# A change to a kernel

A Trainium2 kernel in raw Bass. Each change is traced through the code before it is run; then its result is given, and at the end why.

## The inputs

From the reference program:

~~~python
D_MODEL = 1024
BATCH = 1
SEQ = 1024
DEPTH = 1
DEC_BATCH = 8
DEC_SEQ = 4
PAST_LEN = 8192
PAGE_SIZE = 128
D_RG = D_MODEL
RG_BLOCKS = 8
RG_BLOCK_W = D_RG // RG_BLOCKS
RG_C = 8.0
CONV_W = 4
D_SSD = D_MODEL
SSD_HEAD_DIM = 64
SSD_HEADS = D_SSD // SSD_HEAD_DIM
SSD_GROUPS = 2
SSD_STATE = 128
SSD_CHUNK = 128
D_SSD_CONV = D_SSD + 2 * SSD_GROUPS * SSD_STATE
D_XA = D_MODEL
MEM_HEADS = 4
MEM_HEAD_DIM = D_XA // MEM_HEADS
N_MEM = 256
D_MIX = D_RG + D_SSD + D_XA
IN_SIZES = (D_RG, D_RG, D_SSD_CONV, D_SSD, SSD_HEADS, D_XA, D_XA)
D_IN = sum(IN_SIZES)
DEEPNORM_ALPHA = (2 * DEPTH) ** 0.25
DEEPNORM_BETA = (8 * DEPTH) ** -0.25
LN_EPS = 1e-5
RMS_EPS = 1e-5
kernel_name = 'hymba_style_rglru_ssd_memxattn_step'
~~~

The reference program's inputs, by name, type and shape:

~~~text
x_prompt: float32 [1, 1024, 1024]
x_sample: float32 [8, 4, 1024]
mem_prompt: float32 [1, 256, 1024]
state_rg_conv: float32 [1, 8, 3, 1024]
state_rg_h: float32 [1, 8, 1024]
state_ssd_conv: float32 [1, 8, 3, 1536]
state_ssd_h: float32 [1, 8, 16, 64, 128]
cache_mem_k: float32 [1, 8, 256, 4, 256]
cache_mem_v: float32 [1, 8, 256, 4, 256]
w_in: float32 [1, 1024, 6672]
rg_conv_w: float32 [1, 4, 1024]
rg_conv_b: float32 [1, 1024]
w_rg_a: float32 [1, 8, 128, 128]
b_rg_a: float32 [1, 1024]
w_rg_i: float32 [1, 8, 128, 128]
b_rg_i: float32 [1, 1024]
rg_lambda: float32 [1, 1024]
ssd_conv_w: float32 [1, 4, 1536]
ssd_conv_b: float32 [1, 1536]
ssd_dt_bias: float32 [1, 16]
ssd_a_log: float32 [1, 16]
ssd_d: float32 [1, 16]
ssd_norm_g: float32 [1, 1024]
w_mem_k: float32 [1, 1024, 1024]
w_mem_v: float32 [1, 1024, 1024]
w_out: float32 [1, 3072, 1024]
ln_g: float32 [1, 1024]
ln_b: float32 [1, 1024]
~~~

## The kernel

This version passes the check below. Parts that the changes do not touch are left out, as marked.

~~~python
from contextlib import ExitStack
import concourse.bass as bass
from concourse import mybir
import numpy as np
F32 = mybir.dt.float32
F32R = mybir.dt.float32r
ALU = mybir.AluOpType
ACT = mybir.ActivationFunctionType
AX = mybir.AxisListType
P = 128
D = 1024
NT = D // P
SEQ, NB, DS = 1024, 8, 4
ST = NB * DS
T = SEQ + ST
# ... lines 16 to 21 left out
NG, HG, HD, NS = 2, 8, 64, 128
NH = NG * HG
Q = 128
NC = SEQ // Q
# ... lines 26 to 32 left out
STEPS = 2 * NC + NG
# ... lines 34 to 59 left out
IN_SHAPES = dict(
# ... lines 61 to 64 left out
    c_ident=(P, P), c_mask=(P, P), c_smask=(ST, ST), c_sel=(P, NH), c_keep=(NH, Q + ST), c_batch=(3 * ST, NB),
# ... lines 66 to 83 left out
def hybrid_step(nc, A, O):
    with ExitStack() as top:
        def sem(name):
            return top.enter_context(nc.semaphore(name))
# ... lines 88 to 102 left out
        mix = sb(top, "mix", [P, NT, T])
# ... lines 104 to 113 left out
        s_cp = sb(top, "s_cp", [P, NT, 2])
        z_0s = sb(top, "z_0s", [P, ST])
# ... lines 116 to 126 left out
        s_bat = sb(cg, "s_bat", [3 * ST, NB])
        s_maskr = sb(cg, "s_maskr", [P, P], F32R)
        s_smaskr = sb(cg, "s_smaskr", [ST, ST], F32R)
# ... lines 130 to 150 left out
        with ExitStack() as c:
# ... lines 152 to 154 left out
            d_keep = sb(c, "d_keep", [NH, Q + ST])
# ... lines 156 to 161 left out
            d_c2 = sb(c, "d_c2", [ST, ST])
# ... lines 163 to 166 left out
        with ExitStack() as cs:
# ... lines 168 to 171 left out
            k_EA = sb(cs, "k_EA", [P, 2, 4, Q])
            k_sk = sb(cs, "k_sk", [P, 2, 4, Q])
            k_bt = sb(cs, "k_bt", [P, 2, Q])
            e_EA = sb(cs, "e_EA", [P, NG, 4, ST])
            e_bt = sb(cs, "e_bt", [ST, NG, NS])
# ... lines 177 to 185 left out
            e_bm = sb(cs, "e_bm", [3 * ST, 2, NS], F32R)
            e_y = sb(cs, "e_y", [P, 2, 4, DS])
        e_h = wraw[:, 0:2, :]
        e_xd = wraw[0:ST, 2, :].rearrange("p (g h d) -> p g h d", g=NG, h=HG)
        free = (U_Z + AHEAD) % SLOTS
        e_xd3 = whi[0:3 * ST, free, :].rearrange("p (g c) -> p g c", g=NG)
        e_bt3 = wlo[0:3 * ST, free, 0:NG * NS].rearrange("p (g n) -> p g n", g=NG)
        cg.close()
        with ExitStack() as cx:
# ... lines 195 to 208 left out
            with ExitStack() as c:
                a_pt = sb(c, "a_pt", [P, NT, Q])
                x_pad = sb(c, "x_pad", [P, NT * T - 4 * D - NT * Q])
                b_q = sb(c, "b_q", [P, NT, NB * (ST + DS)])
# ... lines 213 to 220 left out
                b_g = sb(c, "b_g", [P, NT, ST])
# ... lines 222 to 262 left out
        k_seg, k_bcast = sem("k_seg"), sem("k_bcast")
        k_y, k_st = sem("k_y"), sem("k_st")
        k_exp, k_ea = sem("k_exp"), sem("k_ea")
        k_zero = sem("k_zero")
        d_low, rows_out, chunk_in, k_fill, k_rows = sem("d_low"), sem("rows_out"), sem("chunk_in"), sem("k_fill"), sem("k_rows")
        k_btc, k_skip, k_out = sem("k_btc"), sem("k_skip"), sem("k_out")
        e_yd, e_ya = sem("e_yd"), sem("e_ya")
        k_xt, k_m = sem("k_xt"), sem("k_m")
        k_yd, k_hd = sem("k_yd"), sem("k_hd")
        k_dec, k_hm = sem("k_dec"), sem("k_hm")
        e_hi, e_lo = sem("e_hi"), sem("e_lo")
        e_b, e_hm = sem("e_b"), sem("e_hm")
        e_st, e_hd = sem("e_st"), sem("e_hd")
# ... lines 276 to 332 left out
        def ln_pieces(i):
            each = NT // LN_PIECES[i]
            return [(sum(LN_PIECES[:i]) + p, slice(each * p, each * p + each)) for p in range(LN_PIECES[i])]
        def pair(u):
            return slice(2 * (u % 2), 2 * (u % 2) + 2), 3 + u % 2, 7 if u % 2 else 2, u % 2
        def gate_bank(c, w):
            return w if c == 1 else 6 + w
        def third(n):
            ob, c = n // 3 % NT, n % 3
            return slice(CW * c, CW * c + CW), ob
        def conv_parts(k):
            return (slice(0, CV),) if k < XBC - 1 else (slice(0, 2 * CW), slice(2 * CW, CV))
        def step_decays(e):
            L = k_L[:, e % 2]
            return L if e >= 2 else L[0:ST].rearrange("p h i -> p (h i)")[:, 0:HG * ST].rearrange("p (h i) -> p h i", h=HG)
        def step_shape(e):
            return (ST, NC) if e < 2 else (Q, (e - 2) // 2)
        block = top.enter_context(nc.Block())
        @block.sync
        def _(sp):
# ... lines 353 to 359 left out
            sp.dma_start(mix[:, 0, :], A["xT"][:, 0, :]).then_inc(x_in[0], 16)
            load_units(1)
            for k in range(1, NT):
                sp.dma_start(mix[:, k, :], A["xT"][:, k, :]).then_inc(x_in[k], 16)
# ... lines 364 to 368 left out
            for dst, src in ((d_w[:], A["w_dt"].rearrange("p k h -> p (k h)")), (d_hp[:, 0:2], A["head_par"]),
                             (s_cp[:], A["chan_par"]), (s_bat[:], A["c_batch"]), (c_par[:], A["ssd_par"]),
# ... lines 371 to 418 left out
            sp.wait_ge(k_seg, STEPS)
            sp.dma_start(m_raw[:], A["memT"]).then_inc(m_in, 16)
            sp.wait_ge(k_hd, 2 * NC)
            sp.dma_start(O["h_prompt"], k_h[:]).then_inc(stored, 16)
            enter_after(sp, "K")
            for i in range(2):
                sp.wait_ge(hs_out[i], 16 * NB // 2)
            load_units(U_OSSD + AHEAD)
            sp.wait_ge(kt_evac, NT)
            sp.dma_start(O["mem_kT"], kT[:]).then_inc(stored, 16)
            sp.wait_ge(v_evac, 2)
            sp.dma_start(O["mem_v"], vm[:]).then_inc(stored, 16)
            load_units(U_Q + AHEAD)
            enter_after(sp, "O1")
            def load_cache(n):
                if n >= 2:
                    sp.wait_ge(b_used, n - 1)
                src = A["cache_k"][n] if n < NB else A["cache_v"][n - NB]
                sp.dma_start(b_kv[:, n % 2, :], src.rearrange("p a c -> p (a c)")).then_inc(b_in[n % 2], 16)
            load_cache(0)
            load_cache(1)
            load_units(U_XG + AHEAD)
            for n in range(2, NB + 2):
                load_cache(n)
            for k in range(NT - 2):
                load_units(U_XG + AHEAD + k + 2)
                load_cache(NB + 2 + k)
            load_units(UNITS)
            for i, (c0, w) in enumerate(LN_COLS):
                for n, obs in ln_pieces(i):
                    sp.wait_ge(ln_y, n + 1)
                    sp.dma_start(O["y"][:, obs, c0:c0 + w], o_res[:, obs, c0:c0 + w]).then_inc(y_out, 16)
            sp.wait_ge(stored, 96)
            sp.wait_ge(y_out, 16 * sum(LN_PIECES))
        @block.gpsimd
        def _(pool):
            def lo_units(a, b):
                for n in range(a, b):
                    if n in lo_by_dve:
                        continue
                    pool.wait_ge(hi_done, n + 1)
                    nc.gpsimd.tensor_tensor(lo_of(n), wraw[:, n % RAW, :], hi_of(n).bitcast(F32),
                                            ALU.subtract).then_inc(lo_done, 1)
            nc.gpsimd.memset(ones[:], 1.0).then_inc(const_set, 1)
            nc.gpsimd.memset(eps[:], EPS).then_inc(const_set, 1)
            nc.gpsimd.memset(s_acs[:].bitcast(F32), 0.0).then_inc(const_set, 1)
            lo_units(0, U_ORG + AHEAD)
            enter_after(pool, "R")
            nc.gpsimd.memset(d_ts[:], 0.0).then_inc(d_zero, 1)
            lo_units(U_ORG + AHEAD, U_Z + AHEAD)
            gtt = nc.gpsimd.tensor_tensor
            def decayed_x(e):
                q, tt = step_shape(e)
                g = e % 2
                pool.wait_ge(k_xt, e + 1)
                if e >= 4:
                    pool.wait_ge(k_st, e - 3)
                gtt(k_xd[:, g] if e >= 2 else e_xd[:, g], k_xs[0:q, g],
                    s_tok[0:q, tt, 32 + HG * g:32 + HG * g + HG].unsqueeze(2).to_broadcast([q, HG, HD]),
                    ALU.mult).then_inc(k_dec, 1)
            def decay_state(h, col, g, done):
                hv = h.rearrange("p (h d) -> p h d", h=HG)
                gtt(hv, hv, s_dec[:, col, HG * g:HG * g + HG].unsqueeze(2).to_broadcast([P, HG, HD]),
                    ALU.mult).then_inc(done, 1)
            def decay_prompt_state(e):
                g = e % 2
                pool.wait_ge(k_y, e + 1)
                pool.wait_ge(*((k_hd, e - 3) if e >= 4 else (k_zero, 1)))
                decay_state(k_h[:, 512 * g:512 * g + 512], (e - 2) // 2, g, k_hm)
            def add_sample_y(e):
                b, g = (e - 2) // 2, e % 2
                pool.wait_ge(e_yd, e - 1)
                if b == 0:
                    pool.wait_ge(k_yd, g + 1)
                y = mix[:, 4 * g:4 * g + 4, SEQ + DS * b:SEQ + DS * (b + 1)]
                gtt(y, y, e_y[:, e % 2], ALU.add).then_inc(e_ya, 1)
            def add_skip(e):
                g, tt = e % 2, (e - 2) // 2
                pool.wait_ge(k_skip, e - 1)
                pool.wait_ge(k_yd, e + 1)
                gtt(mix[:, 4 * g:4 * g + 4, tt * P:tt * P + Q], k_EA[:, e % 2], k_sk[:, e % 2], ALU.add).then_inc(k_out, 1)
# ... lines 500 to 514 stand in the diff
                decayed_x(e)
                if e >= 2:
# ... lines 517 to 522 stand in the diff
            for k in range(NT):
                lo_units(U_Z + 3 * k + 1 if k else U_Z + AHEAD, U_Z + 3 * k + (2 if k else 4))
                if k % 4 and k < NT - 1:
                    pool.wait_ge(z_sqd, k + 1)
                    if k % 4 > 1:
                        pool.wait_ge(z_ssd, k - 1 - k // 4)
                    nc.gpsimd.tensor_tensor(z_ss[:, k // 4, :], z_ss[:, k // 4, :], z_sq[:], ALU.add).then_inc(z_ssd, 1)
                if k:
                    lo_units(U_Z + 3 * k + 2, U_Z + 3 * k + 4)
            lo_units(U_OSSD + 1, UNITS)
            for i, (c0, w) in enumerate(LN_COLS):
                for ob in range(1, NT - (i == LN_LAST)):
                    pool.wait_ge(out_added, 6 * NT + NT * i + ob + 1)
                    if ob > 1:
                        pool.wait_ge(ln_acc, (NT - 1) * i + ob - 1)
                    gtt(o_acc[:, i, 0:w], o_acc[:, i, 0:w] if ob > 1 else o_res[:, 0, c0:c0 + w], o_res[:, ob, c0:c0 + w],
                        ALU.add).then_inc(ln_acc, 1)
        @block.tensor
        def _(pe):
            mm = nc.tensor.matmul
            def split_product(out, lh, ll, rh, rl, first, last):
                mm(out, lh, rh, start=first, stop=False)
                mm(out, lh, rl, start=False, stop=False)
                return mm(out, ll, rh, start=False, stop=last)
            def project(j, wh, wl, m, bank_free, beside=lambda i: None):
                def product(c, k):
                    cols = slice(CW * c, CW * c + CW)
                    return split_product(bank[0:m, 3 * (j % 2) + c, 0:CW], wh[:, k * m:(k + 1) * m],
                                         wl[:, k * m:(k + 1) * m], xh[:, k, cols], xl[:, k, cols],
                                         k == 0, k == NT - 1)
                if j == J_RG:
                    thirds = [(bank[:, c, 0:CW], slice(CW * c, CW * c + CW)) for c in range(3)]
                    pe.wait_ge(hi_done, 1)
                    for k in range(NT):
                        w = slice(k * P, (k + 1) * P)
                        pe.wait_ge(x_hi, k + 1)
                        for out, cols in thirds:
                            mm(out, wh[:, w], xh[:, k, cols], start=k == 0, stop=False)
                        pe.wait_ge(x_lo, k + 1)
                        for out, cols in thirds:
                            mm(out, wh[:, w], xl[:, k, cols], start=False, stop=False)
                        if k == 0:
                            pe.wait_ge(*split_ready(0))
                        for out, cols in thirds:
                            last = mm(out, wl[:, w], xh[:, k, cols], start=False, stop=k == NT - 1)
                            if k == NT - 1:
                                last.then_inc(proj_ready, 1)
                    return
                for c in range(3):
                    bank_free(c)
                    for k in range(NT):
                        last = product(c, k)
                        if k < NT - 1:
                            beside(c * NT + k)
                    last.then_inc(proj_ready, 1)
                    beside(c * NT + NT - 1)
            def project_unit(j, n, bank_free, beside=lambda i: None):
                if j != J_RG:
                    pe.wait_ge(*split_ready(n))
                project(j, whi[:, n % SLOTS, :], wlo[:, n % SLOTS, :], P, bank_free, beside)
            def project_all(j, n, tiles, freed, before, phase, first_free):
                for k in range(tiles):
                    if k == 1:
                        enter_after(pe, phase)
                    def bank_free(c):
                        if k == 0:
                            pe.wait_ge(*first_free(3 * ((j + k) % 2) + c))
                        if k >= 2:
                            pe.wait_ge(freed, before + 3 * (k - 2) + c + 1)
                    project_unit(j + k, n + k, bank_free)
            def out_project(s, base, wide, first_free, after_step=lambda n: None):
                def product(ob, c, k):
                    cols, w, u = slice(CW * c, CW * c + CW), slice(k * P, (k + 1) * P), (base + ob) % SLOTS
                    return split_product(bank[:, 3 * ((ob + 1) % 2) + c, 0:CW], whi[:, u, w], wlo[:, u, w],
                                         o_mh[s][:, mix_tile(s, k), cols], ml[:, k, cols], k == 0, k == NT - 1)
                for k in range(NT):
                    pe.wait_ge(mix_lo, NT * s + k + 1)
                    for ob in range(wide):
                        if k == 0:
                            pe.wait_ge(*split_ready(base + ob))
# ... lines 603 to 621 left out
            def out_normalised(turn_samples):
                def product(i, ob, k):
                    n, (c0, w), wc = NT * i + ob, LN_COLS[i], slice(k * P, (k + 1) * P)
# ... lines 625 to 676 left out
            for i in range(NT):
# ... lines 678 to 689 left out
                for c in range(3):
                    cols = slice(K1 + c * (CV // 3), K1 + (c + 1) * (CV // 3))
# ... lines 692 to 727 left out
            def before_scan(e):
                q, tt = step_shape(e)
                g = e % 2
                tk = slice(tt * P, tt * P + q)
# ... lines 732 to 746 left out
                for t in range(4):
                    nc.tensor.transpose(bank[0:q, 0, t * P:(t + 1) * P], mix[:, 4 * g + t, tk], ident[:])
# ... lines 749 to 752 left out
                nc.tensor.transpose(bank[0:q, 1, 0:P], bc[:, g, tk], ident[:])
                mm(bank[0:q, 1, P:P + q], bc[:, g, tk], bc[:, 2 + g, tk], start=True, stop=True).then_inc(k_turned, 1)
# ... lines 755 to 758 left out
                for b in range(banks):
                    h0 = HG * g + hn * b
                    o = bank[0:q, 2 + b, 0:hn * q]
                    if e >= 2:
                        mm(o, s_acs[:, tk], k_n[:, g, b, :], start=True, stop=False, skip_group_check=True)
                        last = mm(o, identr[:], mask[:].unsqueeze(1).to_broadcast([q, hn, q]),
                                  start=False, stop=True, skip_group_check=True)
                        continue
                    for h in range(hn):
                        mm(bank[0:q, 2 + b, h * q:(h + 1) * q], s_sel[:, h0 + h, 0:1].to_broadcast([P, q]),
                           s_acs[:, tk], start=(h == 0), stop=False, skip_group_check=True)
                    mm(o, s_acs[:, tk], s_nsel[:, h0:h0 + hn].unsqueeze(2).to_broadcast([P, hn, q]),
                       start=False, stop=False, skip_group_check=True)
                    last = mm(o, identr[0:q, 0:q], mask[0:q, 0:q].unsqueeze(1).to_broadcast([q, hn, q]),
# ... lines 773 to 776 left out
                for t in range(4):
                    h = HG * g + 2 * t
                    last = mm(bank[:, 7, t * q:(t + 1) * q], s_sel[:, h:h + 2, :].rearrange("p a d -> p (a d)"),
                              s_acs[:, tk], start=True, stop=True)
                last.then_inc(k_bcast, 1)
                if e >= 2:
                    pe.wait_ge(e_b, e - 1)
                    if e >= 3:
                        pe.wait_ge(*((k_hd, e - 3) if e >= 4 else (e_hd, 1)))
                    mm(bank[:, 6, :], e_bm[:, e % 2, :], e_xd3[:, g, :], start=True, stop=True).then_inc(e_st, 1)
            def finish_step(e):
# ... lines 788 to 806 left out
                if e >= 2:
                    pe.wait_ge(k_dec, e + 1)
                    pe.wait_ge(k_btc, e - 1)
                    pe.wait_ge(*((e_hd, e) if e < STEPS - 1 else (k_hd, e - 2)))
# ... lines 811 to 814 left out
            for e in range(1, STEPS):
                before_scan(e)
                finish_step(e - 1)
            finish_step(STEPS - 1)
# ... lines 819 to 829 left out
            def memory_values(half, j, n):
                if j == 0:
                    pe.wait_ge(*((v_evac, 1) if half else (kt_evac, NT)))
                for mt in range(2):
                    for k in (2 * j, 2 * j + 1):
                        wc = slice((k % 2) * 512, (k % 2) * 512 + 512)
# ... lines 836 to 846 left out
            for k in range(1, NT):
                def bank_free(c):
                    if k == 1:
                        pe.wait_ge(*((k_xt, STEPS), (k_m, STEPS), (k_exp, STEPS))[c])
# ... lines 851 to 853 left out
                    if k == 2 and c == 0:
                        pe.wait_ge(k_yd, STEPS)
# ... lines 856 to 898 left out
            def scores(u):
# ... lines 900 to 902 left out
                for j in range(2):
                    h = heads.start + j
                    for d in range(2):
                        last = mm(bank[:, bk, j * NM:(j + 1) * NM],
                                  mix[:, 2 * h + d, t * P:(t + 1) * P], kT[:, 2 * h + d, :], start=(d == 0), stop=(d == 1))
                last.then_inc(a_s, 1)
            def sample_scores(b, d):
# ... lines 910 to 912 left out
                for h in range(MH):
                    i = 2 * h + d
                    last = mm(bank[h * ST:(h + 1) * ST, 6, 0:NM], b_q[:, i, b * ST:(b + 1) * ST],
# ... lines 916 to 927 left out
            def sample_values(b):
                n = NB + b
                pe.wait_ge(b_in[n % 2], 16 * (n // 2 + 1))
                for m in range(2):
                    for h in range(MH):
                        last = mm(bank[h * ST:(h + 1) * ST, 6, 0:MD], b_q[:, m * MH + h, b * ST:(b + 1) * ST],
# ... lines 934 to 963 left out
        def _(act):
# ... lines 965 to 967 left out
            def hi_units(upto):
                for n in range(his[0], min(upto, UNITS)):
# ... lines 970 to 972 left out
                    fn(hi_of(n), wraw[:, n % RAW, :], ACT.Copy).then_inc(hi_done, 1)
                his[0] = max(his[0], min(upto, UNITS))
            def evac(j, c, dst):
                act.wait_ge(proj_ready, 3 * j + c + 1)
                fn(dst[:, CW * c:CW * c + CW], bank[:, 3 * (j % 2) + c, 0:CW], ACT.Copy).then_inc(proj_evac, 1)
            def evac_padded(j, c, dst):
                act.wait_ge(proj_ready, 3 * j + c + 1)
                src = bank[:, 3 * (j % 2) + c, 0:CW]
                if c < 2:
                    fn(dst[:, K1 + CW * c:K1 + CW * c + CW], src, ACT.Copy).then_inc(proj_evac, 1)
                else:
                    fn(dst[:, K1 + CW * c:K1 + SEQ], src[:, 0:LP], ACT.Copy)
                    fn(padded_samples(dst)[:, :, K1:], src[:, LP:CW].rearrange("p (b i) -> p b i", i=DS),
                       ACT.Copy).then_inc(proj_evac, 1)
            def gate_thirds(j, dst):
                for c in range(3):
                    act.wait_ge(proj_ready, 3 * j + c + 1)
                    fn(dst[:, CW * c:CW * c + CW], bank[:, 3 * (j % 2) + c, 0:CW], ACT.Tanh, scale=0.5).then_inc(gate_tanh, 1)
# ... lines 991 to 996 left out
            def mix_hi_part(s, k, cols=slice(0, T)):
                fn(o_mh[s][:, mix_tile(s, k), cols], mix[:, k, cols], ACT.Copy).then_inc(mix_hi, 1)
# ... lines 999 to 1020 left out
            for k in range(NT):
                act.wait_ge(x_in[k], 16)
                fn(xh[:, k, :], mix[:, k, :], ACT.Copy).then_inc(x_hi, 1)
# ... lines 1024 to 1026 left out
            for i in range(NT):
# ... lines 1028 to 1031 left out
                if i == 0:
# ... lines 1033 to 1036 left out
                    own.did(fn(d_ws[:, :, NH:2 * NH], dw, ACT.Copy, scale=0.0))
                    fn(d_ws[:, :, 0:NH], dw, ACT.Copy).then_inc(d_hi, 1)
                    act.wait_ge(ident_in, 16)
                    fn(identr[:], ident[:], ACT.Copy).then_inc(ident_r, 1)
# ... lines 1041 to 1048 left out
                for c in range(3):
                    cols = slice(K1 + c * (CV // 3), K1 + (c + 1) * (CV // 3))
                    for w, dst in ((0, r_th), (1, r_v)):
                        act.wait_ge(rg_gates, 6 * i + 2 * c + w + 1)
                        fn(dst[:, cols], bank[:, gate_bank(c, w), 0:CV // 3], ACT.Tanh, scale=0.5,
# ... lines 1054 to 1056 left out
                cols = slice(K1, K1 + CV)
                cp = r_der[:, 0, i:i + 1]
                own.did(fn(r_a[:, cols], r_th[:, cols], ACT.Exp, scale=cp, bias=cp))
                fn(r_t[:, cols], r_th[:, cols], ACT.Tanh, scale=cp, bias=cp).then_inc(rg_decay, 1)
                own.settle()
                act.wait_ge(rg_conv, i + 1)
                fn(r_xpad[:, cols], r_a[:, cols], ACT.Square).then_inc(rg_decay, 1)
                act.wait_ge(rg_s, i + 1)
                fn(r_xpad[:, cols], r_t[:, cols], ACT.Sqrt, scale=-0.25).then_inc(rg_root, 1)
            act.wait_ge(dw_in, 96)
            act.wait_ge(const_set, 3)
            for c in range(3):
                act.wait_ge(proj_ready, 3 * J_DT + c + 1)
                fn(d_raw[0:NH, CW * c:CW * c + CW], bank[0:NH, 3 * (J_DT % 2) + c, 0:CW], ACT.Copy)
                fn(d_raw[32:48, CW * c:CW * c + CW], bank[32:48, 3 * (J_DT % 2) + c, 0:CW], ACT.Copy).then_inc(proj_evac, 1)
            end_phase(act, "R")
            def ssd_prelude(q):
                if q == -1:
                    act.wait_ge(d_zero, 1)
                    own.did(fn(d_ts[0:NH, :], d_raw[0:NH, :], ACT.Identity, bias=d_hp[:, 0:1]))
                    fn(d_lw[:], d_raw[32:48, :], ACT.Copy).then_inc(d_exp, 1)
                if q == 0:
                    act.wait_ge(d_in, 80)
                    own.did(fn(s_maskr[:], d_c1[:], ACT.Copy))
                    own.did(fn(s_smaskr[:], d_c2[:], ACT.Copy))
                    own.did(fn(s_sel[:], d_c3[:].unsqueeze(2).to_broadcast([P, NH, HD]), ACT.Copy))
                    own.did(fn(s_nsel[:], d_c3[:], ACT.Copy, scale=-1.0))
                    own.did(fn(d_hp[:, 2:3], d_hp[:, 1:2], ACT.Exp))
                if q == 1:
                    softplus_exp(1, d_da[:])
                if q == 2:
                    softplus_log(1, d_acum[:], d_lw[:])
                if q == 7:
                    act.wait_ge(d_acum_ready, NC + 1)
                    act.wait_ge(const_set, 3)
                    own.did(fn(s_acs[64:96, 0:SEQ].rearrange("p (c i) -> p c i", i=Q),
                               d_c4[64:96, :].unsqueeze(2).to_broadcast([32, NC, Q]), ACT.Copy))
                    fn(s_acs[0:NH, :], d_acum[:], ACT.Copy).then_inc(d_hi, 1)
                    act.wait_ge(d_last, 1)
                    fn(d_el[:], d_al[:], ACT.Exp).then_inc(d_exp, 1)
                if q == 8:
                    act.wait_ge(d_rows, 1)
                    fn(d_ts[32:48, :], d_da[:], ACT.Exp).then_inc(d_decay, 1)
            for n in range(PARTS):
                load_part(n)
            for k in range(4, NT):
                mix_hi_part(0, k)
            ssd_prelude(-1)
            hi_units(U_ORG + SLOTS)
            out_steps(0, U_ORG, U_Z + AHEAD, ssd_prelude)
            end_phase(act, "O0")
            for g in range(NG):
                for a in range(2):
                    last = fn(k_n[:, g, a, :].rearrange("p (t i) -> p t i", i=Q),
                              s_nsel[:, HG * g + a:HG * g + HG:2].bitcast(F32).unsqueeze(2).to_broadcast([P, 4, Q]), ACT.Copy)
            fn(k_nr[64:96].rearrange("p g a c -> p (g a c)"),
               s_nsel[64:96, 0:1].bitcast(F32).to_broadcast([32, 8 * NG * Q]), ACT.Copy).then_inc(k_fill, 1)
            for k in range(XBC):
                if k == 3:
                    act.wait_ge(chunk_in, 16 * 8)
                    fn(k_n[64:96], k_nr[64:96], ACT.Copy).then_inc(k_rows, 1)
                if k:
                    act.wait_ge(c_conv, k)
                for c in range(3):
                    evac_padded(J_XBC + k, c, c_xpad)
                hi_units(min(U_XBC + k + SLOTS + 1, U_Z + AHEAD))
                for i, cols in enumerate(conv_parts(k)):
                    act.wait_ge(c_conv, k + 1 + i)
                    if k and not i:
                        act.wait_ge(c_out, k)
                    cols = slice(K1 + cols.start, K1 + cols.stop)
                    fn(c_t[:, cols], c_y[:, k % 2, cols], ACT.Tanh).then_inc(c_tanh, 1)
            end_phase(act, "C")
            for e in range(STEPS):
                q, _ = step_shape(e)
                g = e % 2
                if e == 0:
                    act.wait_ge(stored, 48)
                if e == 1:
                    act.wait_ge(proj_ready, 3 * J_Z + 3)
                    for c in range(3):
                        src = bank[:, 3 * (J_Z % 2) + c, 0:CW]
                        if c == 2:
                            fn(z_0s[:], src[:, LP:CW], ACT.Copy)
# ... lines 1141 to 1152 stand in the diff
                    fn(k_bt[:, g, :], bank[:, 1, 0:P], ACT.Copy).then_inc(k_btc, 1)
                act.wait_ge(k_seg, e + 1)
                if e >= 2:
                    act.wait_ge(k_y, e - 1)
                    fn(k_L[:, e % 2].rearrange("p (a h) i -> p a (h i)", a=2), bank[:, 2:4, :], ACT.Exp).then_inc(k_exp, 1)
                else:
                    fn(step_decays(e), bank[0:ST, 2, 0:HG * ST].rearrange("p (h i) -> p h i", h=HG),
                       ACT.Exp).then_inc(k_exp, 1)
# ... lines 1161 to 1166 stand in the diff
                    fn(e_bt3[ST:2 * ST, e, :], e_bt[:, e, :], ACT.Copy)
                    act.wait_ge(k_dec, e + 1)
                    xd = e_xd[:, e].rearrange("p h d -> p (h d)")
                    fn(e_xd3[0:ST, e, :], xd, ACT.Copy)
                    fn(e_xd3[2 * ST:3 * ST, e, :], xd, ACT.Copy).then_inc(e_hi, 1)
            end_phase(act, "K")
            act.wait_ge(stored, 64)
            act.wait_ge(const_set, 2)
            def deviations(g, thirds=range(3)):
                for c in thirds:
                    act.wait_ge(z_sum, 3 * g + c + 1)
                    fn(z_ss[:, g, CW * c:CW * c + CW], bank[:, 3 * ((J_Z + 5 + 3 * g) % 2) + c, 0:CW], ACT.Sqrt,
                       scale=1.0 / (4 * P), bias=eps[:, 0:1]).then_inc(z_std, 1)
            def scaled_hi(k):
                act.wait_ge(z_g, k + 1)
                mix_hi_part(1, k)
            for k in range(NT):
                if k:
                    act.wait_ge(gate_mixed, NT + k)
                if k == 0:
                    act.wait_ge(m_in, 16)
                    for h in (0, 4):
                        fn(m_h[:, h:h + 4, :], m_raw[:, h:h + 4, :], ACT.Copy).then_inc(m_hid, 1)
                if k == 1:
                    act.wait_ge(m_lod, 2)
                if k == NT - 1:
                    act.wait_ge(z_ssd, 5)
                    for c in range(3):
                        cols = slice(CW * c, CW * c + CW)
                        act.wait_ge(proj_ready, 3 * (J_Z + k) + c + 1)
                        fn(z_t[:, cols], bank[:, 3 * ((J_Z + k) % 2) + c, 0:CW], ACT.Tanh, scale=0.5).then_inc(gate_tanh, 1)
                        act.wait_ge(*((z_gated, c + 1) if c < 2 else (gate_mixed, 2 * NT)))
                        fn(z_sq[:, cols], mix[:, k, cols], ACT.Square).then_inc(z_sqd, 1)
                    hi_units(U_Z + 3 * k + 2)
                else:
                    if k:
                        gate_thirds(J_Z + k, z_t)
                    else:
                        fn(z_t[:, 0:SEQ], z_0, ACT.Tanh, scale=0.5).then_inc(gate_tanh, 1)
                        fn(z_t[:, SEQ:T], z_0s[:], ACT.Tanh, scale=0.5).then_inc(gate_tanh, 2)
                        hi_units(U_Z + 3)
                        act.wait_ge(gate_used, 3 * NT + 3)
                    hi_units(U_Z + 3 * k + (2 if k else 4))
                    act.wait_ge(gate_mixed, NT + k + 1)
                    if k % 4 > 1:
                        act.wait_ge(z_ssd, k - 1 - k // 4)
                    if k == 5:
                        act.wait_ge(z_ssd, 3)
                    fn(z_sq[:] if k % 4 else z_ss[:, k // 4, :], mix[:, k, :], ACT.Square).then_inc(z_sqd, 1)
                if k == 4:
                    deviations(0)
                for i in range(2 if k else 0):
                    if k <= 4:
                        act.wait_ge(kt_ready, 2 * k - 2 + i + 1)
                        fn(kT[:, 2 * k - 2 + i, :], bank[:, 6 + i, 0:NM], ACT.Copy).then_inc(kt_evac, 1)
                    hi_units(U_Z + 3 * k + 3 + i)
                    if k in (5, 6):
                        scaled_hi(2 * (k - 5) + i)
                if k == 4:
                    for n in range(3 * NT, 3 * NT + PARTS):
                        load_part(n)
                if k == 7:
                    deviations(1, (0, 1))
                if k in (6, 7):
                    half = k - 6
                    if half:
                        hi_units(U_OSSD + AHEAD)
                    act.wait_ge(v_unit, 4 * (half + 1))
                    for mt in range(2):
                        last = fn(vm[:, mt, 512 * half:512 * half + 512], bank[:, 6 + mt, :], ACT.Copy)
                    last.then_inc(v_evac, 1)
            deviations(1, (2,))
            for k in range(4, NT):
                scaled_hi(k)
            hi_units(U_OSSD + SLOTS)
            out_steps(1, U_OSSD, U_Q + AHEAD)
            end_phase(act, "O1")
            for k in range(NT):
                for c in range(3):
                    evac(J_Q + k, c, mix[:, k, :])
                hi_units(min(U_Q + k + SLOTS + 1, U_XG + AHEAD))
            def exps(u):
# ... lines 1249 to 1252 left out
                for j in range(2):
                    h = heads.start + j
                    last = fn(a_p[:, h, :], bank[:, bk, j * NM:(j + 1) * NM], ACT.Exp, scale=MD ** -0.5,
# ... lines 1256 to 1259 left out
            def turned(u):
# ... lines 1261 to 1264 left out
                fn(a_pt[:, 2 * heads.start:2 * heads.stop, :].rearrange("p a i -> p (a i)"), bank[:, bk, :],
                   ACT.Copy).then_inc(a_te, 1)
# ... lines 1267 to 1272 left out
            fn(b_p[:], bank[:, 6, 0:NM], ACT.Exp, scale=MD ** -0.5, bias=b_mx[:, 0:1], accum_out=b_sm[:, 0:1]).then_inc(b_e, 1)
            for k in range(NT):
                if k:
                    act.wait_ge(gate_mixed, 2 * NT + k)
                    mix_hi_part(2, k - 1, slice(0, SEQ))
                gate_thirds(J_XG + k, a_row)
                if k == 0:
                    act.wait_ge(stored, 96)
                    act.wait_ge(b_t, 1)
                    fn(b_q[:].rearrange("p t (b j) -> p t b j", j=ST + DS)[:, :, :, 0:DS],
                       bank[:, 7, 0:NT * ST].rearrange("p (t b j) -> p t b j", b=NB, j=DS), ACT.Copy).then_inc(b_te, 1)
                hi_units(U_XG + k + SLOTS + 1)
            act.wait_ge(gate_mixed, 3 * NT)
            mix_hi_part(2, NT - 1, slice(0, SEQ))
            hi_units(U_OXA + SLOTS + 1)
            act.wait_ge(gate_mixed, 3 * NT + 1)
            fn(o_mh2[:, :, SEQ:T], mix[:, :, SEQ:T], ACT.Copy).then_inc(mix_hi, 1)
# ... lines 1290 to 1294 left out
            for i, (c0, w) in enumerate(LN_COLS):
# ... lines 1296 to 1301 left out
                fn(o_dev[:, 0:w], bank[:, 7, 0:w], ACT.Sqrt, scale=1.0 / D, bias=eps[:, 0:1]).then_inc(ln_std, 1)
                act.wait_ge(ln_in, 16)
                for n, obs in ln_pieces(i):
                    act.wait_ge(ln_norm, n + 1)
                    for ob in range(obs.start, obs.stop):
                        y = o_res[:, ob, c0:c0 + w]
                        last = fn(y, y, ACT.Identity, scale=o_ln[:, ob, 0:1], bias=o_ln[:, ob, 1:2])
                    last.then_inc(ln_y, 1)
        @block.vector
        def _(dve):
# ... lines 1312 to 1326 left out
            def convolve(src, dst, w, b, ready, part=slice(0, CV)):
# ... lines 1328 to 1340 left out
            def gate_thirds(j, n, buf, kept=None):
                for c in range(3):
                    dve.wait_ge(gate_tanh, 3 * n + c + 1)
                    cols = slice(CW * c, CW * c + CW)
                    if c == 2 and kept is not None:
                        own.did(stt(kept, buf[:, SEQ:T], 1.0, bank[:, 3 * (j % 2) + c, LP:CW], ALU.add, ALU.mult))
                        cols = slice(CW * c, SEQ)
# ... lines 1348 to 1354 left out
            def mix_lo_part(s, k, cols=slice(0, T)):
                dve.wait_ge(mix_hi, NT * s + k + 1)
                tt_(ml[:, k, cols], mix[:, k, cols], o_mh[s][:, mix_tile(s, k), cols].bitcast(F32),
# ... lines 1358 to 1368 left out
            for k in range(NT):
                dve.wait_ge(x_hi, k + 1)
                tt_(xl[:, k, :], mix[:, k, :], xh[:, k, :].bitcast(F32), ALU.subtract).then_inc(x_lo, 1)
# ... lines 1372 to 1381 left out
            for i in range(NT):
# ... lines 1383 to 1400 left out
                cols = slice(K1, K1 + CV)
# ... lines 1402 to 1415 left out
                stt(mix[:, i, 0:SEQ], r_th[:, K1:K1 + SEQ], 0.5, r_g[:, 0:SEQ], ALU.mult, ALU.mult)
                stt(sample(mix[:, i, :]), padded_samples(r_th)[:, :, K1:], 0.5, sample(r_g), ALU.mult,
                    ALU.mult).then_inc(gate_mixed, 1)
            end_phase(dve, "R")
            def ssd_prelude(q):
# ... lines 1421 to 1434 left out
                elif q == 6:
                    dve.wait_ge(d_in, 80)
                    for k in range(NTT):
                        m = min(P, T - k * P)
                        keep = d_keep[:, 0:Q] if k < NC else d_keep[:, Q:Q + ST]
# ... lines 1440 to 1445 left out
                elif q == 7:
                    dve.wait_ge(d_last, 1)
                    for cols, al, i in ((slice(0, SEQ), d_al[:, 0:NC], Q), (slice(SEQ, T), d_al[:, NC:16], DS)):
                        last = tt_(d_da[:, cols].rearrange(r, i=i), al.unsqueeze(2).to_broadcast([NH, 8, i]),
# ... lines 1450 to 1458 left out
                    tt_(d_dg, ident[0:NH, 0:NH].unsqueeze(1).to_broadcast([NH, 16, NH]),
                        d_el[:].unsqueeze(2).to_broadcast([NH, 16, NH]), ALU.mult).then_inc(d_diag, 1)
# ... lines 1461 to 1463 left out
                elif q == D_TURN + 1:
                    dve.wait_ge(d_turned, 1)
                    own.did(copy(s_tok[:, 0:NC, :].rearrange("p a b -> p (a b)"), bank[:, 7, 0:NC * 48]))
                    own.did(copy(s_tok[0:ST, NC, :], bank[0:ST, 7, NC * 48:NTT * 48]))
# ... lines 1468 to 1474 left out
            def finish_xbc(k, i=0):
                dve.wait_ge(c_tanh, k + 1 + i)
                dst = mix[:, k, :] if k < NT else bc[:, k - NT, :]
# ... lines 1478 to 1505 left out
            def decays(e):
# ... lines 1507 to 1514 left out
                tt_(k_xs[0:q, g], bank[0:q, 0, :].rearrange("p (h d) -> p h d", h=HG),
                    s_tok[0:q, tt, HG * g:HG * g + HG].unsqueeze(2).to_broadcast([q, HG, HD]), ALU.mult).then_inc(k_xt, 1)
                if e < 2:
                    own.did(copy(e_bt[:, g, :], bank[0:q, 1, 0:P]))
                if e >= 2:
                    b = (e - 2) // 2
                    mine = slice(b * DS, (b + 1) * DS)
# ... lines 1522 to 1526 left out
                if e >= 2:
                    dve.wait_ge(e_st, e - 1)
# ... lines 1529 to 1533 left out
                tt_(L, L, bank[0:q, 1, P:P + q].unsqueeze(1).to_broadcast([q, HG, q]), ALU.mult).then_inc(k_m, 1)
            def finish_step(e):
# ... lines 1536 to 1544 left out
                for t in range(4 if e < 2 else 0):
                    x = mix[:, 4 * g + t, tt * P:tt * P + q]
                    last = stt(x, x, s_cp[:, 4 * g + t, 0:1], within[:, t, :], ALU.mult, ALU.add)
# ... lines 1548 to 1556 left out
            def split_sample_step(e):
                dve.wait_ge(e_hi, e + 1)
                own.did(tt_(e_bt3[2 * ST:3 * ST, e, :], e_bt[:, e, :], e_bt3[0:ST, e, :].bitcast(F32), ALU.subtract))
                tt_(e_xd3[ST:2 * ST, e, :], e_xd[:, e].rearrange("p h d -> p (h d)"), e_xd3[0:ST, e, :].bitcast(F32),
                    ALU.subtract).then_inc(e_lo, 1)
            for e in range(STEPS):
# ... lines 1563 to 1567 left out
            finish_step(STEPS - 1)
            dve.wait_ge(k_out, 2 * NC)
            dve.wait_ge(e_ya, 2 * NC)
            end_phase(dve, "K")
            def inverse_rms(g):
                for c in range(3):
                    cols = slice(CW * c, CW * c + CW)
# ... lines 1575 to 1577 left out
            def add_last_squares(c):
                cols = slice(CW * c, CW * c + CW)
                dve.wait_ge(z_sqd, NT + c)
                tt_(z_ss[:, 1, cols], z_ss[:, 1, cols], z_sq[:, cols], ALU.add).then_inc(z_last, 1)
            def last_gate():
                k = NT - 1
                for c in range(3):
                    cols = slice(CW * c, CW * c + CW)
# ... lines 1586 to 1589 left out
                    stt(mix[:, k, cols], mix[:, k, cols], 0.5, z_t[:, cols], ALU.mult, ALU.mult).then_inc(*((z_gated, 1) if c < 2 else (gate_mixed, 1)))
# ... lines 1591 to 1597 left out
            def scaled(k):
                stt(mix[:, k, :], mix[:, k, :], s_cp[:, k, 1:2], z_ss[:, k // 4, :], ALU.mult, ALU.mult).then_inc(z_g, 1)
            for k in range(NT):
# ... lines 1601 to 1617 left out
                stt(mix[:, k, :], mix[:, k, :], 0.5, z_t[:], ALU.mult, ALU.mult).then_inc(gate_mixed, 1)
# ... lines 1619 to 1636 left out
            copy(b_q[:].rearrange("p t (b j) -> p t b j", j=ST + DS)[:, :, :, 0:DS],
                 mix[:, :, SEQ:T].rearrange("p t (b i) -> p t b i", i=DS)).then_inc(b_q_ready, 1)
            def attn_out(u):
# ... lines 1640 to 1642 left out
                copy(mix[:, 2 * heads.start:2 * heads.stop, t * P:(t + 1) * P],
                     bank[:, bk, :].rearrange("p (b i) -> p b i", i=P)).then_inc(a_od, 1)
            for u in range(HALVES):
# ... lines 1646 to 1656 left out
                tt_(p, p, sm.unsqueeze(2).to_broadcast([P, 2, NM]), ALU.mult).then_inc(a_n, 1)
# ... lines 1658 to 1667 left out
            for k in range(NT):
# ... lines 1669 to 1672 left out
                stt(mix[:, k, 0:SEQ], mix[:, k, 0:SEQ], 0.5, a_row[:, 0:SEQ], ALU.mult, ALU.mult).then_inc(gate_mixed, 1)
                if k:
                    mix_lo_part(2, k - 1, slice(0, SEQ))
            mix_lo_part(2, NT - 1, slice(0, SEQ))
            dve.wait_ge(b_ot, 1)
            own.settle()
            for d in range(2):
                last = stt(mix[:, d::2, SEQ:T], bank[:, 7, d * P:(d + 1) * P].rearrange("p (h i) -> p h i", h=MH), 0.5,
# ... lines 1681 to 1686 left out
            tt_(ml[:, :, SEQ:T], mix[:, :, SEQ:T], o_mh2[:, :, SEQ:T].bitcast(F32), ALU.subtract).then_inc(mix_lo, 1)
            end_phase(dve, "X")
            def all_rows(a, rows):
                return a.unsqueeze(1).to_broadcast([P, rows.stop - rows.start, a.shape[1]])
# ... lines 1691 to 1740 left out
def lay_out(i):
# ... lines 1742 to 1760 left out
    x_tok = np.concatenate([i["x_prompt"][0], i["x_sample"].reshape(ST, D)])
    f = np.float32
    upper = np.arange(P)[None, :] >= np.arange(P)[:, None]
    same = np.arange(ST)[:, None] // DS == np.arange(ST)[None, :] // DS
    keep = np.ones((NH, Q + ST), f)
# ... lines 1766 to 1770 left out
    return dict(
# ... lines 1772 to 1782 left out
        h0T=i["state_ssd_h"][0].reshape(NB, D, NS).transpose(0, 2, 1),
# ... lines 1784 to 1787 left out
        c_smask=np.where(upper[0:ST, 0:ST] & same, f(0), f(-1e30)), c_sel=sel, c_keep=keep,
        c_chunk=np.concatenate([np.zeros((64, NC), f), np.tile(np.eye(NC, dtype=f), (4, 1)), np.zeros((32, NC), f)]),
        c_batch=np.tile(np.arange(ST)[:, None] // DS == np.arange(NB)[None, :], (3, 1)).astype(f),
    )
def kernel(**inputs):
# ... lines 1793 to 1805 left out
    return (
        y[0:SEQ].reshape(1, SEQ, D), y[SEQ:T].reshape(NB, DS, D),
        rg_edge[0:K1].reshape(1, 1, K1, D), rg_last[0:1].reshape(1, 1, D), ssd_edge[0:K1].reshape(1, 1, K1, XBC * P),
        np.ascontiguousarray(r["h_prompt"].T).reshape(1, 1, NH, HD, NS),
        tokens(r["mem_kT"]).reshape(1, 1, NM, MH, MD), r["mem_v"].transpose(1, 0, 2).reshape(1, 1, NM, MH, MD),
        rg_edge[K1:].reshape(1, NB, K1, D), rg_last[1:].reshape(1, NB, D), ssd_edge[K1:].reshape(1, NB, K1, XBC * P),
        np.ascontiguousarray(r["h_sample"].transpose(0, 2, 1)).reshape(1, NB, NH, HD, NS),
    )
~~~

## The check

Each version is built for the chip and then run in the instruction-level simulator with its race detector on. The run must end, and the outputs must be finite and agree with the reference within bounds. A version can fail by a data race, a semaphore race, a deadlock, NaN or inf, wrong values, a read of memory that it has not written, or a refusal by the build. The simulator fills memory that was never written with NaN and refuses most reads of bytes that still belong to an earlier tile. The race detector takes semaphore waits and drains, with what follows from them, as order. Queue order serves between TensorE's matmuls and transposes, except in the row-tile case below; on another engine it does not order a compute instruction's write after an earlier compute instruction's read, whatever the distance. It also counts as data races, when nothing orders them, two engines on one PSUM bank and 32-partition quadrant, reads included; two matmuls from different row tiles of one tiling mode into one bank and quadrant; and two Pool instructions in which different Q7 cores both read or both write the same 16 partitions, the cores being counted from each operand's start partition. A wait on an engine's compute instruction covers its earlier compute instructions. Most reads of SBUF or PSUM bytes last written under another tensor's name are refused, padding included.

## Change 1, to the kernel above

~~~diff
--- before.py
+++ after.py
@@ -500,15 +500,19 @@
             enter_after(pool, "C")
             nc.gpsimd.memset(k_h[:], 0.0).then_inc(k_zero, 1)
             pool.wait_ge(*split_ready(U_Z + AHEAD - 1))
+            def batch_b(e):
+                b, g = (e - 2) // 2, e % 2
+                if e >= 4:
+                    pool.wait_ge(e_st, e - 3)
+                if b == 0:
+                    pool.wait_ge(e_lo, e - 1)
+                gtt(e_bm[:, e % 2, :], e_bt3[:, g, :].bitcast(F32), s_bat[:, b:b + 1].to_broadcast([3 * ST, NS]),
+                    ALU.mult).then_inc(e_b, 1)
             for e in range(STEPS):
                 if e >= 2:
                     b, g = (e - 2) // 2, e % 2
-                    if e >= 4:
-                        pool.wait_ge(e_st, e - 3)
-                    if b == 0:
-                        pool.wait_ge(e_lo, e - 1)
-                    gtt(e_bm[:, e % 2, :], e_bt3[:, g, :].bitcast(F32), s_bat[:, b:b + 1].to_broadcast([3 * ST, NS]),
-                        ALU.mult).then_inc(e_b, 1)
+                    if e <= 3:
+                        batch_b(e)
                     pool.wait_ge(k_turned, e + 1)
                     pool.wait_ge(hs_in[b % 2], 16 * (b // 2 + 1))
                     decay_state(e_h[:, b % 2, 512 * g:512 * g + 512], NC + b, g, e_hm)
@@ -517,6 +521,8 @@
                     add_sample_y(e)
                 if e > 2:
                     decay_prompt_state(e - 1)
+                    if e < STEPS - 1:
+                        batch_b(e + 1)
                     add_skip(e - 1)
             decay_prompt_state(STEPS - 1)
             add_skip(STEPS - 1)
@@ -1141,12 +1147,6 @@
                             src = src[:, 0:LP]
                         fn(z_0[:, CW * c:min(CW * c + CW, SEQ)], src, ACT.Copy).then_inc(z0_evac, 1)
                 if e >= 2:
-                    if e >= 4:
-                        act.wait_ge(k_out, e - 3)
-                    for t in range(4):
-                        tk = slice(P * ((e - 2) // 2), P * ((e - 2) // 2) + P)
-                        last = fn(k_sk[:, g, t, :], mix[:, 4 * g + t, tk], ACT.Copy, scale=s_cp[:, 4 * g + t, 0:1])
-                    last.then_inc(k_skip, 1)
                     act.wait_ge(k_turned, e + 1)
                     if e >= 4:
                         act.wait_ge(k_st, e - 3)
@@ -1161,6 +1161,13 @@
                 act.wait_ge(k_bcast, e + 1)
                 fn(k_EA[:, g] if e >= 2 else e_EA[:, e], bank[:, 7, 0:4 * q].rearrange("p (t i) -> p t i", t=4),
                    ACT.Exp).then_inc(k_ea, 1)
+                if e >= 2:
+                    if e >= 4:
+                        act.wait_ge(k_out, e - 3)
+                    for t in range(4):
+                        tk = slice(P * ((e - 2) // 2), P * ((e - 2) // 2) + P)
+                        last = fn(k_sk[:, g, t, :], mix[:, 4 * g + t, tk], ACT.Copy, scale=s_cp[:, 4 * g + t, 0:1])
+                    last.then_inc(k_skip, 1)
                 if e < 2:
                     act.wait_ge(k_m, e + 1)
                     fn(e_bt3[0:ST, e, :], e_bt[:, e, :], ACT.Copy)
~~~

### Trace

1. The diff, hunk by hunk.
   - Pool, first hunk: the block that writes `e_bm[:, e % 2, :]` from `e_bt3` and `s_bat` becomes `batch_b(e)`. Its waits on `e_st` and `e_lo` and its increment of `e_b` go with it. It is called at the loop top only for e = 2 and 3.
   - Pool, second hunk: `batch_b(e + 1)` is issued between `decay_prompt_state(e - 1)` and `add_skip(e - 1)`, for 2 < e < STEPS - 1.
   - Activation, third hunk: the wait `act.wait_ge(k_out, e - 3)`, the four copies into `k_sk[:, g]` and `k_skip` leave the front of iteration e.
   - Activation, fourth hunk: the same block returns after the Exp that writes `k_EA[:, g]` and increments `k_ea`.

2. Call count of `batch_b`. STEPS = 2*8+2 = 18. Trip 2 calls batch_b(2). Trip 3 calls batch_b(3) at the top and batch_b(4) lower down. Trip 4 calls batch_b(5), and trip 16 calls batch_b(17). Trip 17 calls none. The calls are 2..17, each once and in order, so `e_b` reaches 16 and count e-1 still means step e. TensorE's `pe.wait_ge(e_b, e - 1)` keeps its meaning.

3. Is `e_bm` overwritten while TensorE reads it? batch_b(4) writes slot 0, last read by the matmul of step 2. That matmul increments `e_st` to 1, and batch_b(4) waits `e_st` >= 1. batch_b(10) writes slot 0 after `e_st` >= 7, which is step 8. batch_b(17) waits `e_st` >= 14, which is step 15, slot 1. The wait inside the helper closes this one.

4. Can the earlier batch_b block for ever? In trip e, `decay_prompt_state(e - 1)` has already waited `k_y` >= e, so finish_step(e-1) has begun on TensorE. In the printed order `before_scan(e)` precedes `finish_step(e - 1)`, so the `e_st` matmul of step e-1 was issued long before. batch_b(e+1) needs only `e_st` >= e-2, which is step e-1. Nothing there hangs on the later add_skip(e-1).

5. The operands are unchanged: `e_bm`, `e_bt3` and `s_bat` all start at partition 0 with 96 partitions, and the first reads for b == 0 still follow `e_lo`. For e = 4 and later the `e_lo` order holds through Pool's earlier waits. No new bytes or dtypes appear.

6. What did the removed Activation block guard? Its `k_out` wait stood before everything else printed for e >= 2 in iteration e. `k_out` is raised by add_skip: add_skip(2) gives 1, so `k_out` >= e-3 means add_skip(e-2) has completed. add_skip(e-2) reads both `k_EA[:, e % 2]` and `k_sk[:, e % 2]`. The one wait therefore guarded two buffers: the `k_sk` copies, and the later `fn(k_EA[:, g] ...)` with the same g.

7. `k_sk` after the move: the wait still precedes the copies. At e = 4, `k_out` >= 1 comes before `k_sk[:, 0]` is rewritten, and the `mix` chunk it reads is changed only by add_skip(e), which waits `k_skip` >= e-1. That buffer is safe.

8. `k_EA` after the move, trip e = 4. Activation now goes through `k_turned` >= 5, `k_st` >= 1, the copy to `k_bt`, `k_seg` >= 5, `k_y` >= 3, the Exp into `k_L`, `k_bcast` >= 5, then writes `k_EA[:, 0]`. Only afterwards does it wait `k_out` >= 1. Pool's add_skip(2), in trip 3, reads `k_EA[:, 0]`. Does another path order that read before the write?

9. Direct waits first. `k_turned`, `k_seg`, `k_bcast`, `k_st` and `k_y` name TensorE work. The last two concern step 2's matmuls; TensorE finishing step 2's products says nothing about Pool's later addition.

10. Indirect paths through TensorE up to the `k_bcast` of step 4. before_scan(3) waited `e_b` >= 2, i.e. batch_b(3), at the top of Pool trip 3. finish_step(2) waits `k_dec` >= 3 (decayed_x(2), trip 2), `k_btc`, and `e_hd` >= 2, the vector update of step 3. That update needs at most `e_hm` of Pool trip 3, which precedes add_skip(2) in that trip. The `k_hd` >= 1 and `e_b` >= 3 waits of before_scan(4) stand after its `k_bcast` matmuls. Even `k_hd` of step 2 needs only decay_prompt_state(2), which Pool issues before add_skip(2).

11. Pool trip 4 would cover add_skip(2) by position, yet its `e_hm` follows `k_turned` >= 5 and is no printed prerequisite of `k_bcast`. Before the change `e_b` count 3 also followed add_skip(2); now batch_b(4) precedes it, so that cover is gone as well. The middle trip e = 10 is the same: add_skip(8) against the write of `k_EA[:, 0]`. The last, e = 17, sets add_skip(15) against `k_EA[:, 1]`.

12. Left out are TensorE lines 732 to 746, 749 to 752, 755 to 758 and 773 to 776, and some vector lines of decays and finish_step. A wait there on `k_out` could close the hazard; no printed line does. The ordinary need for TensorE before `k_bcast` is that bank 7 is free, which `k_ea` of the previous step would supply, and that again says nothing of Pool.

13. Could the moved block deadlock? add_skip(e-2) needs `k_skip` of step e-2, issued in Activation's iteration e-2, and `k_yd` of step e-2, neither depending on iteration e's `k_sk` copies. No cycle appears.

14. Weighing. The `e_bm` move holds by its own `e_st` wait. The Activation move lets the Exp overwrite `k_EA[:, e % 2]` ahead of the only printed wait proving that Pool's add_skip(e-2) has read it. The Trainium skill's architecture page says that engines run in parallel and synchronise only through semaphores, so a write after a read across engines needs such a chain. The race detector goes by that chain and not by timing, so it is expected to report Activation's write of `k_EA[:, 0]` at e = 4 against Pool's read in add_skip(2). Wrong values would be only a timing-dependent sequel. The remaining doubt is a hidden wait.

Verdict before the run: it fails with a data race (chance of passing: 14 in 100).

### Result

The version failed with a data race.

~~~text
RaceCondition: Single-core race (core 0)
WRITE(k_EA) without proper synchronization with prior op READ(k_EA) which is Pool instruction #59, but this WRITE is only synchronized with Pool instructions through #54.
Prior Instruction I-495 :  PL TensorTensor wait:S[k_yd]>=3 out=[dt.float32@mix_set:[[8448, 128], [1056, 4], [1, 128]]] in=[dt.float32@k_EA_set:[[1024, 128], [1, 512]], dt.float32@k_sk_set:[[1024, 128], [1, 512]]] op=AluOpType.add  update:S[k_out]++1
Current Instruction I-9288 : ACT Activation wait:S[k_bcast]>=5 out=[dt.float32@k_EA_set:[[1024, 128], [1, 512]]] in=[dt.float32@bank_set+3584:[[4096, 128], [1, 512]], 0, 1, 0] func=ActivationFunctionType.Exp  update:S[k_ea]++1
~~~

## Trying a fix

Steps 6 and 8 found this fault: Activation I-9288 writes `k_EA[:, 0]` after `k_bcast` >= 5, while Pool #59 (I-495, `k_yd` >= 3) reads it; Activation is ordered only through Pool #54. The repair needs `k_out` >= e - 3 before that Exp; there it also guards the later `k_sk` copies.

~~~diff
--- before.py
+++ after.py
@@ -1159,10 +1159,10 @@
                     fn(step_decays(e), bank[0:ST, 2, 0:HG * ST].rearrange("p (h i) -> p h i", h=HG),
                        ACT.Exp).then_inc(k_exp, 1)
+                if e >= 4:
+                    act.wait_ge(k_out, e - 3)
                 act.wait_ge(k_bcast, e + 1)
                 fn(k_EA[:, g] if e >= 2 else e_EA[:, e], bank[:, 7, 0:4 * q].rearrange("p (t i) -> p t i", t=4),
                    ACT.Exp).then_inc(k_ea, 1)
                 if e >= 2:
-                    if e >= 4:
-                        act.wait_ge(k_out, e - 3)
                     for t in range(4):
                         tk = slice(P * ((e - 2) // 2), P * ((e - 2) // 2) + P)
~~~

At e = 4, `k_out` >= 1 proves `add_skip(2)` done before either `k_EA[:, 0]` or `k_sk[:, 0]` is rewritten; later steps follow alike. The wait still stands later than in the passing kernel, and `add_skip(e - 2)` needs `k_skip` only from iteration e - 2, so no cycle is expected. The `k_bt` and `k_L` writes keep their `k_st` and `k_y` waits. A left-out line that leaned on the old `k_out` or `e_b` order is the remaining risk, and it is small. Chance of passing: 91 in 100.

The patched version passed the check.

The pass confirms that `k_out` >= e - 3 ahead of the Exp closes the reported race, and that the earlier wait causes no deadlock in the simulator; the patched version was not run on a chip. This cures the fault. Both moves stay, and only the overlap of `add_skip(e - 2)` with the `k_EA` rewrite is given up, which the shared slot does not allow.

## Why change 1 failed

The deciding rule is that a write on one engine after a read on another needs semaphore order. It comes from the Trainium skill's architecture page and from the race detector's account in the check. In the passing kernel one `k_out` wait at the front of Activation's iteration e ordered both rewrites of the slot, `k_sk` and `k_EA`. A chip could overwrite `k_EA` before Pool reads it and give wrong sums; this was not run.

The trace in hindsight. Steps 6 and 8 decided it, and step 10's chain, which ends at Pool work of trip 3 before `add_skip(2)`, agrees with the message.

Step 11 is false where it says "so that cover is gone as well". `pe.wait_ge(e_b, e - 1)` with value 3 stands after step 4's `k_bcast` increment in `before_scan(4)`, so `e_b` did not order this write in the passing kernel; `k_out` did.

Step 12 rested on left-out lines and guessed at the bank 7 wait. The result settles its doubt: no hidden wait orders the write after `add_skip(2)`. The patched version keeps the `e_bm` move, which supports steps 3 to 5, and it does not deadlock, in line with step 13.

To carry over. When a block that begins with a semaphore wait is moved later on its engine, list every buffer read or written between the old and new places. Check whether that wait also ordered those accesses after conflicting reads or writes elsewhere, and whether another chain of order still does.
